# A change to a kernel

A Trainium2 kernel in Tile. Each change is traced through the code before it is run; then its result is given, and at the end why.

## The inputs

From the reference program:

~~~python
D_MODEL = 1024
BATCH = 1
SEQ = 1024
DEPTH = 2
N_A = max(1, DEPTH // 2)
N_B = DEPTH - N_A
D_CONV = D_MODEL
CONV_K = 3
N_HEADS = 16
HEAD_DIM = D_MODEL // N_HEADS
D_ATTN = N_HEADS * HEAD_DIM
Q_BLOCK = 128
EPS = 1e-6
kernel_name = "yoco_shortconv_stickbreaking_adaln"
_drawn_inputs = setup_inputs
def setup_inputs(seed: int = 0) -> dict:
    key = jax.random.key(seed)
    ks = jax.random.split(key, 20)
    D = D_MODEL
    nrm = lambda k, shape, s: jax.random.normal(k, shape, jnp.float32) * s
    return {
        "x": nrm(ks[0], (BATCH, SEQ, D), 1.0),
        "c": nrm(ks[1], (BATCH, D), 1.0),
        "a_mod_w": nrm(ks[2], (N_A, D, 3 * D), 0.02),
        "a_mod_b": nrm(ks[3], (N_A, 3 * D), 0.01),
        "a_norm_g": 1.0 + nrm(ks[4], (N_A, D), 0.02),
        "a_w_in": nrm(ks[5], (N_A, D, 4 * D_CONV), D ** -0.5),
        "a_conv_w": nrm(ks[6], (N_A, CONV_K, D_CONV), CONV_K ** -0.5),
        "a_w_out": nrm(ks[7], (N_A, D_CONV, D), D_CONV ** -0.5),
        "kv_mod_w": nrm(ks[8], (D, 2 * D), 0.02),
        "kv_mod_b": nrm(ks[9], (2 * D,), 0.01),
        "kv_norm_g": 1.0 + nrm(ks[10], (D,), 0.02),
        "w_kv": nrm(ks[11], (D, 2 * D_ATTN), D ** -0.5),
        "b_mod_w": nrm(ks[12], (N_B, D, 3 * D), 0.02),
        "b_mod_b": nrm(ks[13], (N_B, 3 * D), 0.01),
        "b_norm_g": 1.0 + nrm(ks[14], (N_B, D), 0.02),
        "b_w_qz": nrm(ks[15], (N_B, D, 2 * D_ATTN), D ** -0.5),
        "b_w_out": nrm(ks[16], (N_B, D_ATTN, D), D_ATTN ** -0.5),
        "final_norm_g": 1.0 + nrm(ks[17], (D,), 0.02),
    }
def setup_inputs(seed=0):
    import zlib
    import numpy as np
    out = dict(_drawn_inputs(seed))
    spreads = {}
    factors = {'a_mod_b': 3.91,
     'a_norm_g': 3.72,
     'kv_mod_b': 8.0,
     'kv_norm_g': 8.0,
     'b_mod_b': 8.0,
     'b_norm_g': 8.0,
     'final_norm_g': 2.885}
    for name, (base, spread) in spreads.items():
        noise = np.random.default_rng([zlib.crc32(name.encode()), seed]).standard_normal(out[name].shape)
        drawn = base * np.exp(spread * noise) if base else spread * noise
        out[name] = __import__('jax').numpy.asarray(drawn.astype(out[name].dtype))
    for name, factor in factors.items():
        out[name] = (out[name] * factor).astype(out[name].dtype)
    return out
~~~

## The kernel

This version passes the check below.

~~~python
import math
from contextlib import ExitStack
import concourse.bass as bass
import concourse.tile as tile
from concourse import mybir
from concourse._compat import with_exitstack
from concourse.masks import make_identity, make_upper_triangular
F32 = mybir.dt.float32
F32R = mybir.dt.float32r
AF = mybir.ActivationFunctionType
ALU = mybir.AluOpType
AX = mybir.AxisListType.X
P = 128
D = 1024
T = 1024
KT = D // P
HALF = 512
NH = T // HALF
DH = 64
NPAIR = 8
EPS = 1e-6
NSFX = 5
SPILL = NPAIR - 2
EARLY = 4
WARM = (6, 6, 3)
WARM_X = 8
REST = (0, 0, 4, 0, 0, 0, 0, 0)
CHUNKS = ((0, 512), (512, 768), (768, 1024))
C_C, C_AB, C_KVB, C_BB, C_AG, C_KVG, C_BG, C_FG, C_CW = 0, 8, 32, 48, 72, 80, 88, 96, 104
@with_exitstack
def decoder_kernel(ctx, tc, vecs, xT, a_mod, kv_mod, b_mod, w_in, w_out_a, w_kv, w_qz, w_out_b, outT):
    nc = tc.nc
    PSUM = bass.MemoryType.PSUM
    const = ctx.enter_context(tc.tile_pool(name="const", bufs=1))
    wpool = ctx.enter_context(tc.tile_pool(name="wpool", bufs=1))
    xk = ctx.enter_context(tc.tile_pool(name="xk", bufs=16))
    dram = ctx.enter_context(tc.tile_pool(name="dram", bufs=1, space=bass.MemoryType.DRAM))
    psum = ctx.enter_context(tc.tile_pool(name="psum", bufs=1, space=PSUM))
    PS_BUFS = {"mm": 2, "z": 2, "tr": 2, "o": 2}
    seq = [0]
    def ps_tile(tag):
        return psum.tile([P, HALF], F32, name=f"ps_{tag}", tag=tag, bufs=PS_BUFS[tag])
    def ps_any():
        tags = ("mm", "z", "tr")
        seq[0] += 1
        return ps_tile(tags[seq[0] % len(tags)])
    vec = const.tile([P, 128], F32, name="vec")
    nc.sync.dma_start(vec, vecs)
    ident = const.tile([P, P], F32, name="ident")
    make_identity(nc, ident)
    floor = const.tile([P, HALF + P], F32, name="floor")
    nc.gpsimd.memset(floor[:, :HALF], 0.0)
    make_upper_triangular(nc, floor[:, HALF:])
    minus = const.tile([P, 1], F32, name="minus")
    nc.gpsimd.memset(minus, -1.0)
    cs = const.tile([P, 8], F32, name="cs")
    nc.scalar.activation(cs, vec[:, C_C:C_C + 8], AF.Sigmoid)
    nc.vector.tensor_mul(cs, cs, vec[:, C_C:C_C + 8])
    one = const.tile([P, 1], F32, name="one")
    nc.gpsimd.memset(one, 1.0)
    x1_dram = dram.tile([KT, P, T], F32, name="x1_dram")
    og_dram = [dram.tile([NPAIR, P, T], F32, name=f"og_{part}") for part in ("hi", "lo")]
    def raw_tile():
        return wpool.tile([P, KT * P], F32, name="raw", tag="raw", bufs=3)
    def sum_groups(out, src):
        n = src.shape[1] // P
        for c0 in range(0, n, 4):
            w = min(4, n - c0)
            ps = ps_tile("o")
            for i in range(w):
                nc.tensor.transpose(ps[:, i * P:(i + 1) * P], src[:, (c0 + i) * P:(c0 + i + 1) * P], ident)
            nc.vector.tensor_reduce(out[:, c0:c0 + w], ps[:, :w * P].rearrange("p (n k) -> p n k", k=P), AX, ALU.add)
            yield slice(c0, c0 + w)
    def column_sums(out, src):
        for _ in sum_groups(out, src):
            pass
    def column_totals(terms, n):
        ps = ps_tile("o")[:, :n]
        for k, (src, factor) in enumerate(terms):
            for i in range(n):
                nc.tensor.matmul(ps[:, i:i + 1], lhsT=src[:, i * P:(i + 1) * P], rhs=factor,
                                 start=(k == 0 and i == 0), stop=(k == len(terms) - 1 and i == n - 1))
        return ps
    def gemv(w, part, stage=None):
        acc = tmp.tile([P, D], F32, name="gacc", tag="gacc", bufs=1)
        width = D if stage else HALF
        for kt in range(KT):
            for c0 in range(0, D, width):
                raw = stage() if stage else tmp.tile([P, HALF], F32, name="graw", tag="graw", bufs=3)
                nc.sync.dma_start(raw, w[kt * P:(kt + 1) * P, part * D + c0:part * D + c0 + width])
                sl = slice(c0, c0 + width)
                if kt == 0:
                    nc.vector.tensor_scalar(acc[:, sl], raw, cs[:, 0:1], None, op0=ALU.mult)
                else:
                    nc.vector.scalar_tensor_tensor(acc[:, sl], raw, cs[:, kt:kt + 1], acc[:, sl],
                                                   op0=ALU.mult, op1=ALU.add)
        return acc
    def warm(src, n):
        for _ in range(n):
            nc.tensor.matmul(ps_tile("z")[:, :P], lhsT=src[:, :P], rhs=src[:, :P], start=True, stop=True)
    def mod_vec(w, part, bias_col, name, stage=None, gain_col=None):
        acc = gemv(w, part, stage)
        s = const.tile([P, 8], F32, name="gsum", tag="gsum", bufs=2)
        v = const.tile([P, 8], F32, name=name)
        b0 = bias_col + 8 * part
        for c in sum_groups(s, acc):
            nc.vector.tensor_add(v[:, c], s[:, c], vec[:, b0 + c.start:b0 + c.stop])
            if gain_col is not None:
                nc.vector.scalar_tensor_tensor(v[:, c], v[:, c], 1.0, vec[:, gain_col + c.start:gain_col + c.stop],
                                               op0=ALU.add, op1=ALU.mult)
        return v
    def split(hi, lo, full, lo_eng):
        nc.scalar.activation(hi, full, AF.Copy)
        lo_eng.tensor_tensor(lo, full, hi.bitcast(F32), op=ALU.subtract)
    def load_weights(src, gain=None, hi_tag="whi", lo_tag="wlo", pool=None, bufs=2, stage=None, shift=None):
        raw = (stage or raw_tile)()
        nc.sync.dma_start(raw, src)
        hi = (pool or wpool).tile([P, KT * P], F32R, name="whi", tag=hi_tag, bufs=bufs)
        lo = (pool or wpool).tile([P, KT * P], F32R, name="wlo", tag=lo_tag, bufs=bufs)
        terms = raw if gain is None else scaled(raw, gain, shift)
        split(hi, lo, raw, nc.gpsimd)
        return terms, hi, lo
    def scaled(raw, gain, shift):
        terms = shift_terms(raw, shift)
        raw3 = raw.rearrange("p (k n) -> p k n", k=KT)
        nc.vector.tensor_tensor(raw3, raw3, gain.unsqueeze(2).broadcast_to([P, KT, P]), op=ALU.mult)
        return terms
    def shift_terms(raw, shift):
        acc = const.tile([P, P], F32, name="bacc", tag="bacc", bufs=3)
        nc.vector.tensor_scalar(acc, raw[:, 0:P], shift[:, 0:1], None, op0=ALU.mult)
        for kt in range(1, KT):
            nc.vector.scalar_tensor_tensor(
                acc, raw[:, kt * P:(kt + 1) * P], shift[:, kt:kt + 1], acc, op0=ALU.mult, op1=ALU.add)
        return acc
    def shift_bias(acc, tag):
        bias = const.tile([P, 1], F32, name="bias", tag="bias", bufs=8)
        ps = ps_tile(tag)
        nc.tensor.transpose(ps[:, :P], acc, ident)
        nc.vector.tensor_reduce(bias, ps[:, :P], AX, ALU.add)
        return bias
    def linear(ps, w, ah, al, sl, kts=range(KT)):
        hi, lo = w
        for kt in kts:
            wh, wl = hi[:, kt * P:(kt + 1) * P], lo[:, kt * P:(kt + 1) * P]
            nc.tensor.matmul(ps, lhsT=wh, rhs=ah[kt][:, sl], start=(kt == kts[0]), stop=False)
            nc.tensor.matmul(ps, lhsT=wh, rhs=al[kt][:, sl], start=False, stop=False)
            nc.tensor.matmul(ps, lhsT=wl, rhs=ah[kt][:, sl], start=False, stop=(kt == kts[-1]))
    def rms_columns(ssq, lo_t=0, hi_t=T, more=None, total=None):
        n = (hi_t - lo_t) // P
        v = const.tile([P, 8], F32, name="rv", tag="rv", bufs=2)[:, :n]
        y = const.tile([P, 8], F32, name="ry", tag="ry", bufs=2)[:, :n]
        t = const.tile([P, 8], F32, name="rt", tag="rt", bufs=2)[:, :n]
        if total is not None:
            pass
        elif more is None:
            column_sums(v, ssq[:, lo_t:hi_t])
            total = v
        else:
            total = column_totals([(ssq[:, lo_t:hi_t], one), (more, one)], n)
        nc.vector.tensor_scalar(v, total, 1.0 / D, EPS, op0=ALU.mult, op1=ALU.add)
        I32 = mybir.dt.int32
        nc.vector.tensor_scalar(t.bitcast(I32), v.bitcast(I32), 1, None, op0=ALU.arith_shift_right)
        nc.vector.tensor_scalar(y.bitcast(I32), t.bitcast(I32), -1.0, float(0x5F3759DF), op0=ALU.mult, op1=ALU.add)
        for _ in range(3):
            nc.vector.tensor_mul(t, y, y)
            nc.vector.scalar_tensor_tensor(t, t, -0.5, v, op0=ALU.mult, op1=ALU.mult)
            nc.vector.scalar_tensor_tensor(y, t, 1.5, y, op0=ALU.add, op1=ALU.mult)
        return y
    def row_block(y, c0, w):
        pb = ps_tile("o")
        for i in range(w):
            nc.tensor.transpose(pb[:, i * P:(i + 1) * P], y[:, c0 + i:c0 + i + 1].broadcast_to([P, P]), ident)
        return pb[:, :w * P]
    def rms_rows(y, rbc, lo_t=0, hi_t=T):
        n = (hi_t - lo_t) // P
        for c0 in range(0, n, 4):
            w = min(4, n - c0)
            nc.vector.tensor_copy(rbc[:, lo_t + c0 * P:lo_t + (c0 + w) * P], row_block(y, c0, w))
    def rms_scale(ssq, rbc, lo_t=0, hi_t=T):
        rms_rows(rms_columns(ssq, lo_t, hi_t), rbc, lo_t, hi_t)
    def halves():
        return [slice(h * HALF, (h + 1) * HALF) for h in range(NH)]
    papw = ExitStack()
    yk = papw.enter_context(tc.tile_pool(name="yk", bufs=16))
    tmp = papw.enter_context(tc.tile_pool(name="tmpa", bufs=1))
    def stile():
        return tmp.tile([P, HALF], F32, name="s", tag="s", bufs=10)
    rbc_a = const.tile([P, T], F32, name="rbc", tag="rbc", bufs=1)
    def ytile():
        return xk.tile([P, T], F32, name="stage", tag="xk")
    M_B, M_C, M_U, M_Z = 0, 1, 2, 3
    def gain_half(c, out):
        acc = tmp.tile([P, HALF], F32, name="hacc", tag="graw", bufs=3)
        cols = slice(D + c * HALF, D + (c + 1) * HALF)
        for kt in range(0, KT, 2):
            raw = ytile()
            nc.sync.dma_start(raw.rearrange("p (k n) -> p k n", k=2),
                              a_mod[kt * P:(kt + 2) * P, cols].rearrange("(k p) n -> p k n", p=P))
            for k, sl in enumerate(halves()):
                if kt + k == 0:
                    nc.vector.tensor_scalar(acc, raw[:, sl], cs[:, 0:1], None, op0=ALU.mult)
                else:
                    nc.vector.scalar_tensor_tensor(acc, raw[:, sl], cs[:, kt + k:kt + k + 1], acc,
                                                   op0=ALU.mult, op1=ALU.add)
            if c == 0 and kt // 2 < len(WARM):
                warm(raw, WARM[kt // 2])
            if kt + 2 < KT:
                yield
        column_sums(out, acc)
        b0 = C_AB + KT + 4 * c
        nc.vector.tensor_add(out, out, vec[:, b0:b0 + 4])
        nc.vector.scalar_tensor_tensor(out, out, 1.0, vec[:, C_AG + 4 * c:C_AG + 4 * c + 4], op0=ALU.add, op1=ALU.mult)
        yield
    gain_a = [const.tile([P, 4], F32, name=f"gain_a{c}") for c in range(2)]
    for _ in gain_half(0, gain_a[0]):
        pass
    rest = gain_half(1, gain_a[1])
    first = {M_C: load_weights(w_in[M_C * KT], stage=ytile)}
    xh, xl = [], []
    ssq = ps_tile("o")[:, :KT]
    for kt in range(KT):
        xr = ytile()
        nc.sync.dma_start(xr, xT[kt * P:(kt + 1) * P, :])
        if kt == 0:
            warm(xr, WARM_X)
        h = yk.tile([P, T], F32R, name="xh", tag="yk")
        l = yk.tile([P, T], F32R, name="xl", tag="yk")
        for sl in halves() if kt < 2 else (slice(0, T),):
            g = gain_a[kt // 4][:, kt % 4:kt % 4 + 1]
            nc.scalar.activation(h[:, sl], xr[:, sl], AF.Copy, scale=g)
            nc.vector.scalar_tensor_tensor(l[:, sl], xr[:, sl], g, h[:, sl].bitcast(F32), op0=ALU.mult, op1=ALU.subtract)
        xh.append(h)
        xl.append(l)
        if kt == 0:
            first[M_U] = load_weights(w_in[M_U * KT], stage=ytile)
        nc.scalar.activation(xr, xr, AF.Square)
        with tc.high_priority():
            for i in range(KT):
                nc.tensor.matmul(ssq[:, i:i + 1], lhsT=xr[:, i * P:(i + 1) * P], rhs=one,
                                 start=(kt == 0 and i == 0), stop=(kt == KT - 1 and i == KT - 1))
        if kt == 3:
            raw_b = ytile()
            nc.sync.dma_start(raw_b, w_in[M_B * KT])
        for _ in range(REST[kt]):
            next(rest)
        if kt == 3:
            hi_b, lo_b = (tmp.tile([P, 2 + T], F32R, name="wb", tag="v", bufs=2)[:, :T] for _ in range(2))
            split(hi_b, lo_b, raw_b, nc.gpsimd)
            first[M_B] = raw_b, hi_b, lo_b
    def lin(w):
        out = []
        for sl in halves():
            ps = ps_any()
            linear(ps, w, xh, xl, sl)
            out.append(ps)
        return out
    for m in (M_C, M_U):
        pss = lin(first[m][1:])
        first[m] = first[m][0], [stile() for _ in pss]
        for s, ps in zip(first[m][1], pss):
            nc.scalar.activation(s, ps, AF.Copy)
    with tc.high_priority():
        y_a = rms_columns(None, total=ssq)
        shift_a = mod_vec(a_mod, 0, C_AB, "shift_a", ytile)
        rms_rows(y_a, rbc_a)
    first[M_B] = first[M_B][0], lin(first[M_B][1:])
    def modulated(x, gain, rms, shift, hi, lo):
        nc.vector.scalar_tensor_tensor(x, x, gain, rms, op0=ALU.mult, op1=ALU.mult)
        nc.scalar.activation(hi, x, AF.Identity, bias=shift)
        nc.vector.scalar_tensor_tensor(lo, x, shift, hi.bitcast(F32), op0=ALU.add, op1=ALU.subtract)
    nh = [xk.tile([P, T], F32R, name="nh", tag="xk") for _ in range(KT)]
    nl = [xk.tile([P, T], F32R, name="nl", tag="xk") for _ in range(KT)]
    with tc.high_priority():
        for sl in halves():
            for kt in range(KT):
                x = stile()
                nc.sync.dma_start(x, xT[kt * P:(kt + 1) * P, sl])
                modulated(x, gain_a[kt // 4][:, kt % 4:kt % 4 + 1], rbc_a[:, sl], shift_a[:, kt:kt + 1],
                          nh[kt][:, sl], nl[kt][:, sl])
    PARTS = [("gate_a", a_mod, 2, C_AB, None), ("shift_kv", kv_mod, 0, C_KVB, None),
             ("gain_kv", kv_mod, 1, C_KVB, C_KVG), ("shift_b", b_mod, 0, C_BB, None),
             ("gain_b", b_mod, 1, C_BB, C_BG), ("gate_b", b_mod, 2, C_BB, None)]
    mods = {}
    def late(m):
        if m in first:
            raw, pss = first[m]
        else:
            w = load_weights(w_in[m * KT])
            raw, pss = w[0], lin(w[1:])
        out = []
        bias = shift_bias(shift_terms(raw, shift_a), "o")
        for sl, ps in zip(halves(), pss):
            s = ps if m in (M_C, M_U) else stile()
            nc.vector.tensor_mul(s, ps, rbc_a[:, sl])
            nc.scalar.activation(s, s, AF.Identity, bias=bias)
            out.append(s)
        return out
    def proj(m, j):
        if j == 0:
            return late(m)
        w = load_weights(w_in[m * KT + j])[1:]
        out = []
        for sl in halves():
            ps = ps_any()
            linear(ps, w, nh, nl, sl)
            out.append(ps)
        return out
    yh, yl = [], []
    for j in range(KT):
        def cw(i):
            c0 = C_CW + i * KT + j
            return vec[:, c0:c0 + 1]
        v = tmp.tile([P, 2 + T], F32, name="v", tag="v", bufs=2)
        nc.vector.memset(v[:, 0:2], 0.0)
        yh_j = yk.tile([P, T], F32R, name="yh", tag="yk")
        yl_j = yk.tile([P, T], F32R, name="yl", tag="yk")
        sc = proj(M_C, j)
        if j > 0:
            for h, ps in enumerate(sc):
                sc[h] = stile()
                nc.scalar.activation(sc[h], ps, AF.Copy)
        su = proj(M_U, j)
        if j == 0:
            ready = proj(M_B, 0), proj(M_Z, 0)
        cvs = []
        for h in range(NH):
            o = h * HALF
            nc.vector.tensor_mul(v[:, 2 + o:2 + o + HALF], su[h], sc[h])
            cv = stile()
            nc.scalar.activation(cv, v[:, 2 + o:2 + o + HALF], AF.Copy, scale=cw(2))
            nc.vector.scalar_tensor_tensor(cv, v[:, 1 + o:1 + o + HALF], cw(1), cv, op0=ALU.mult, op1=ALU.add)
            nc.vector.scalar_tensor_tensor(cv, v[:, o:o + HALF], cw(0), cv, op0=ALU.mult, op1=ALU.add)
            cvs.append(cv)
        sb = ready[0] if j == 0 else proj(M_B, j)
        for h in range(NH):
            nc.vector.tensor_mul(cvs[h], sb[h], cvs[h])
        sz = ready[1] if j == 0 else proj(M_Z, j)
        for h, sl in enumerate(halves()):
            sg = stile()
            nc.scalar.activation(sg, sz[h], AF.Sigmoid)
            nc.vector.tensor_mul(sg, sz[h], sg)
            nc.gpsimd.tensor_tensor(sg, sg, cvs[h], op=ALU.mult)
            split(yh_j[:, sl], yl_j[:, sl], sg, nc.gpsimd)
        yh.append(yh_j)
        yl.append(yl_j)
        if 2 <= j < 2 + len(PARTS):
            name, w, part, bcol, gcol = PARTS[j - 2]
            mods[name] = mod_vec(w, part, bcol, name, gain_col=gcol)
    rbc_b = const.tile([P, T], F32, name="rbc", tag="rbc", bufs=1)
    x1h = [xk.tile([P, T], F32R, name="x1h", tag="xk") for _ in range(KT)]
    x1l = [xk.tile([P, T], F32R, name="x1l", tag="xk") for _ in range(KT)]
    for sl in halves():
        ssq1 = tmp.tile([P, HALF], F32, name="ssq1", tag="graw", bufs=3)
        xs = []
        for j in range(KT):
            w = load_weights(w_out_a[j])[1:]
            xr = stile()
            xs.append(xr)
            nc.sync.dma_start(xr, xT[j * P:(j + 1) * P, sl])
            ps = ps_any()
            linear(ps, w, yh, yl, sl)
            nc.vector.scalar_tensor_tensor(xr, ps, mods["gate_a"][:, j:j + 1], xr, op0=ALU.mult, op1=ALU.add)
            nc.sync.dma_start(x1_dram[j, :, sl], xr)
            if j == 0:
                nc.scalar.activation(ssq1, xr, AF.Square)
            else:
                sq = tmp.tile([P, HALF], F32, name="sq1", tag="graw", bufs=3)
                nc.scalar.activation(sq, xr, AF.Square)
                nc.vector.tensor_add(ssq1, ssq1, sq)
        rms_scale(ssq1, rbc_b[:, sl], 0, HALF)
        for kt, x in enumerate(xs):
            nc.vector.tensor_mul(x, x, rbc_b[:, sl])
            split(x1h[kt][:, sl], x1l[kt][:, sl], x, nc.vector if sl.start and kt % 2 else nc.gpsimd)
        if sl.start == 0:
            def first_raw(raw, w, m):
                nc.sync.dma_start(raw, w)
                return raw, scaled(raw, mods["gain_" + m], mods["shift_" + m])
            firsts = [
                first_raw(tmp.tile([P, D], F32, name="raw1", tag="gacc", bufs=1), w_kv[0], "kv"),
                first_raw(tmp.tile([P, 2 + T], F32, name="raw1", tag="v", bufs=2)[:, :T], w_qz[0], "b"),
                first_raw(raw_tile(), w_kv[NPAIR], "kv")]
    def parts(raw, pool=wpool, tags=("whi", "wlo"), bufs=2):
        hi, lo = (pool.tile([P, KT * P], F32R, name=n, tag=t, bufs=bufs) for n, t in zip(("whi", "wlo"), tags))
        split(hi, lo, raw, nc.gpsimd)
        return hi, lo
    first_w = [parts(raw) for raw, _ in firsts[:2]]
    papw.close()
    att = ctx.enter_context(tc.tile_pool(name="att", bufs=1, reuse_waits="tile"))
    sfx = [att.tile([P, T + 1], F32, name=f"sfx{i}") for i in range(NSFX)]
    for t in sfx:
        nc.vector.memset(t[:, T:], 1.0)
    nrow = [0]
    vt = att.tile([P, 1 + HALF], F32, name="vt")
    def next_sfx():
        nrow[0] += 1
        return sfx[nrow[0] % NSFX]
    def prepared(src, gain, shift):
        terms, hi, lo = load_weights(src, gain, shift=shift)
        return with_bias((hi, lo), terms)
    def with_bias(w, terms):
        bias = []
        def late():
            if not bias:
                bias.append(shift_bias(terms, "mm"))
            return bias[0]
        return w, late
    def projected(w, sl, ps_get=lambda: ps_tile("mm")):
        ps = ps_get()
        linear(ps, w, x1h, x1l, sl)
        return ps
    def half(a):
        return slice(a * DH, (a + 1) * DH)
    def project_qkv(p):
        def qk_tile(name):
            return att.tile([P, T], F32R, name=name, tag="qk", bufs=10)
        def move(dst, src):
            nc.sync.dma_start(dst.bitcast(F32), src.bitcast(F32))
        def evacuate(src, bias, hi, lo):
            bias = bias()
            nc.scalar.activation(hi, src, AF.Identity, bias=bias)
            nc.vector.scalar_tensor_tensor(lo, src, bias, hi.bitcast(F32), op0=ALU.add, op1=ALU.subtract)
        A, B = half(0), half(1)
        kl = [qk_tile("kl") for _ in range(2)]
        kh = [qk_tile("kh") for _ in range(2)]
        def keys(sl, t, bias):
            evacuate(t, bias, kh[0][:, sl], kl[0][:, sl])
            for k in (kh, kl):
                move(k[1][A, sl], k[0][B, sl])
                move(k[1][B, sl], k[0][B, sl])
                move(k[0][B, sl], k[0][A, sl])
        qq = [qk_tile("qq") for _ in range(2)]
        def queries(sl, t, bias):
            ql = att.tile([P, HALF], F32, name="ql", tag="pt", bufs=2).bitcast(F32R)
            evacuate(t, bias, qq[0][:, sl], ql)
            move(qq[1][B, sl], qq[0][B, sl])
            move(qq[1][A, sl], ql[B])
            move(qq[0][B, sl], ql[A])
        vv = []
        def values(sl, src, bias):
            if sl.start == 0:
                nc.gpsimd.memset(vt[:, :1], 0.0)
            else:
                nc.gpsimd.tensor_copy(vt[:, :1], vt[:, HALF:])
            nc.scalar.activation(vt[:, 1:], src, AF.Identity, bias=bias())
            t = att.tile([P, HALF], F32, name="dv", tag="pt", bufs=2)
            nc.gpsimd.tensor_tensor(t, vt[:, :HALF], vt[:, 1:], op=ALU.subtract)
            ps = ps_tile("tr")
            for i in range(4):
                nc.tensor.transpose(ps[:, i * P:(i + 1) * P], t[:, i * P:(i + 1) * P], ident)
            v = att.tile([P, 4, 4, DH], F32R, name="vv", tag="vv", bufs=4)
            src = ps.rearrange("p (b a d) -> p b a d", b=4, a=2)
            nc.scalar.activation(v[:, :, 0::3, :], src, AF.Copy)
            nc.vector.tensor_tensor(v[:, :, 1:3, :], src, v[:, :, 0::3, :].bitcast(F32), op=ALU.subtract)
            vv.append(v)
        if p == 0:
            first_w.append(parts(firsts[2][0], att, ("vv", "vv"), 4))
            (kw, kb), (qw, qb), (vw, vb) = (with_bias(w, terms) for w, (_, terms) in zip(first_w, firsts))
            for sl in halves():
                keys(sl, projected(kw, sl, ps_any), kb)
                queries(sl, projected(qw, sl, ps_any), qb)
                values(sl, projected(vw, sl, ps_any), vb)
        else:
            kw, kb = prepared(w_kv[p], mods["gain_kv"], mods["shift_kv"])
            for sl in halves():
                keys(sl, projected(kw, sl), kb)
            qw, qb = prepared(w_qz[p], mods["gain_b"], mods["shift_b"])
            for sl in halves():
                queries(sl, projected(qw, sl), qb)
            vw, vb = prepared(w_kv[NPAIR + p], mods["gain_kv"], mods["shift_kv"])
            for sl in halves():
                values(sl, projected(vw, sl), vb)
        return [(kh[a], kl[a], qq[a]) for a in range(2)], vv
    SC = 1.0 / math.sqrt(DH)
    def attention(p, heads, vv):
        o = att.tile([P, T], F32, name="o", tag="o", bufs=2)
        for a in range(2):
            kh, kl, qq = heads[a]
            own, oth = half(a), half(1 - a)
            for g in range(4):
                if g % 2 == 0:
                    ops = ps_tile("o")
                ocol = (g % 2) * 2 * P
                first = True
                sf = [next_sfx() for _ in range(2)]
                for c in reversed(range(g // 2 + 1)):
                    c0 = c * HALF
                    rows = []
                    for r in range(2):
                        i = 2 * g + r
                        n = (i + 1) * P
                        w = min(HALF, n - c0)
                        qs = slice(i * P, (i + 1) * P)
                        zps = ps_tile("z")
                        nc.tensor.matmul(zps[:, :w], lhsT=qq[:, qs], rhs=kh[:, c0:c0 + w], start=True, stop=False)
                        nc.tensor.matmul(zps[:, :w], lhsT=qq[:, qs], rhs=kl[:, c0:c0 + w], start=False, stop=True)
                        s0 = T - n + c0
                        om = sf[r][:, s0:s0 + w]
                        nc.scalar.activation(om, zps[:, :w], AF.Sigmoid, scale=-SC)
                        rev = om[:, ::-1]
                        z0 = HALF + P - w if s0 + w == T else 0
                        nc.vector.tensor_tensor_scan(rev, rev, floor[:, z0:z0 + w][:, ::-1], sf[r][:, s0 + w:s0 + w + 1],
                                                     op0=ALU.mult, op1=ALU.max)
                        rows.append(om)
                    for jp in reversed(range(2 * c, min(2 * c + 2, g + 1))):
                        last = jp == g
                        w = 384 if last else 512
                        tp = ps_tile("tr")
                        blocks = [(2 * jp, 0), (2 * jp, 1)] + ([(2 * jp + 1, 1)] if last else [(2 * jp + 1, 0), (2 * jp + 1, 1)])
                        for s, (jb, r) in enumerate(blocks):
                            nc.tensor.transpose(tp[:, s * P:(s + 1) * P], rows[r][:, jb * P - c0:(jb + 1) * P - c0], ident)
                        ah = att.tile([P, HALF], F32R, name="ah", tag="ah", bufs=2)
                        al = att.tile([P, HALF], F32R, name="al", tag="al", bufs=2)
                        nc.scalar.activation(ah[:, :w], tp[:, :w], AF.Identity, bias=minus)
                        nc.vector.scalar_tensor_tensor(al[:, :w], tp[:, :w], -1.0, ah[:, :w].bitcast(F32),
                                                       op0=ALU.add, op1=ALU.subtract)
                        for jj in range(2):
                            jb = 2 * jp + jj
                            vs = vv[jb // 4][:, jb % 4, 2 * a:2 * a + 2, :].rearrange("p a d -> p (a d)")
                            if last and jj == 1:
                                rs, cols = slice(2 * P, 3 * P), slice(ocol + P, ocol + 2 * P)
                            else:
                                rs, cols = slice(jj * 2 * P, (jj + 1) * 2 * P), slice(ocol, ocol + 2 * P)
                            end = jp == 0 and jj == 1
                            nc.tensor.matmul(ops[:, cols], lhsT=vs, rhs=ah[:, rs], start=first, stop=False)
                            nc.tensor.matmul(ops[:, cols], lhsT=vs, rhs=al[:, rs], start=False, stop=end)
                            first = False
                if g % 2 == 1:
                    sl = slice((g // 2) * HALF, (g // 2 + 1) * HALF)
                    nc.scalar.activation(o[own, sl], ops[oth, :], AF.Copy)
                    nc.vector.tensor_add(o[own, sl], ops[own, :], o[own, sl])
        return o
    def silu_z(p):
        w, bias = prepared(w_qz[NPAIR + p], mods["gain_b"], mods["shift_b"])
        out = []
        for sl in halves():
            ps = projected(w, sl)
            t = att.tile([P, HALF], F32, name="sgb", tag="sz", bufs=3)
            nc.scalar.activation(t, ps, AF.Sigmoid, bias=bias())
            nc.vector.scalar_tensor_tensor(t, ps, bias(), t, op0=ALU.add, op1=ALU.mult)
            out.append((sl, t))
        return out
    def gate(p, o, pts):
        for sl, t in pts:
            nc.gpsimd.tensor_tensor(o[:, sl], o[:, sl], t, op=ALU.mult)
    cur = project_qkv(0)
    for p in range(NPAIR):
        o = attention(p, *cur)
        if p + 1 < NPAIR:
            sz = silu_z(p)
            gate(p, o, sz)
            if p < SPILL:
                for sl, t in sz:
                    nc.scalar.activation(t.bitcast(F32R), o[:, sl], AF.Copy)
                    nc.gpsimd.tensor_tensor(o[:, sl].bitcast(F32R), o[:, sl], t, op=ALU.subtract)
                    nc.sync.dma_start(og_dram[0][p, :, sl], t)
                    nc.sync.dma_start(og_dram[1][p, :, sl], o[:, sl])
            else:
                o_before = o
            cur = project_qkv(p + 1)
    sz = silu_z(NPAIR - 1)
    def og_split(full):
        h = xk.tile([P, T], F32R, name="oh", tag="xk")
        l = xk.tile([P, T], F32R, name="ol", tag="xk")
        split(h, l, full, nc.vector)
        oh.append(h)
        ol.append(l)
    def residual(j):
        x2 = att.tile([P, T], F32, name="x2", tag="qk", bufs=10)
        nc.sync.dma_start(x2, x1_dram[j])
        return x2
    def add_out(x2, j, sl, w, kts):
        ps = ps_any()[:, :sl.stop - sl.start]
        linear(ps, w, oh, ol, sl, kts)
        nc.vector.scalar_tensor_tensor(x2[:, sl], ps, mods["gate_b"][:, j:j + 1], x2[:, sl], op0=ALU.mult, op1=ALU.add)
    oh, ol = [], []
    ws = [load_weights(w_out_b[0])[1:]]
    for p in range(SPILL):
        for parts, src, name in ((oh, og_dram[0], "oh"), (ol, og_dram[1], "ol")):
            t = xk.tile([P, T], F32R, name=name, tag="xk")
            nc.sync.dma_start(t.bitcast(F32), src[p])
            parts.append(t)
    x2 = []
    for j in range(EARLY):
        if j > 0:
            ws.append(load_weights(w_out_b[j])[1:])
        x2.append(residual(j))
        for sl in halves():
            add_out(x2[j], j, sl, ws[j], range(SPILL))
    og_split(o_before)
    gate(NPAIR - 1, o, sz)
    og_split(o)
    last_w = {kt: load_weights(w_out_b[:, :, kt * P:(kt + 1) * P].rearrange("j p n -> p j n"))[1:]
              for kt in range(SPILL, KT)}
    ssq2 = att.tile([P, T], F32, name="ssq2", tag="o", bufs=2)
    rbc_c = const.tile([P, T], F32, name="rbc", tag="rbc", bufs=1)
    def squares(j, sl, keep=False):
        sq = None
        if j == 0:
            nc.scalar.activation(ssq2[:, sl], x2[j][:, sl], AF.Square)
        else:
            sq = att.tile([P, HALF], F32, name="sq2", tag="sz", bufs=3)[:, :sl.stop - sl.start]
            nc.scalar.activation(sq, x2[j][:, sl], AF.Square)
            if not keep:
                nc.vector.tensor_add(ssq2[:, sl], ssq2[:, sl], sq)
        nc.scalar.activation(x2[j][:, sl], x2[j][:, sl], AF.Copy, scale=vec[:, C_FG + j:C_FG + j + 1])
        return sq
    for j in range(EARLY):
        for sl in halves():
            ps = ps_any()
            k = slice(j * P, (j + 1) * P)
            for kt in range(SPILL, KT):
                hi, lo = last_w[kt]
                nc.tensor.matmul(ps, lhsT=hi[:, k], rhs=oh[kt][:, sl], start=(kt == SPILL), stop=False)
                nc.tensor.matmul(ps, lhsT=hi[:, k], rhs=ol[kt][:, sl], start=False, stop=False)
                nc.tensor.matmul(ps, lhsT=lo[:, k], rhs=oh[kt][:, sl], start=False, stop=(kt == KT - 1))
            nc.vector.scalar_tensor_tensor(x2[j][:, sl], ps, mods["gate_b"][:, j:j + 1], x2[j][:, sl],
                                           op0=ALU.mult, op1=ALU.add)
            squares(j, sl)
    def finish(sl):
        rms_scale(ssq2, rbc_c, sl.start, sl.stop)
        for j in range(KT):
            eng = nc.vector if j % 3 == 2 else nc.gpsimd
            eng.tensor_tensor(x2[j][:, sl], x2[j][:, sl], rbc_c[:, sl], op=ALU.mult)
            nc.sync.dma_start(outT[j * P:(j + 1) * P, sl], x2[j][:, sl])
    def finish_last(sl, sq):
        w = sl.stop - sl.start
        scale = row_block(rms_columns(ssq2, sl.start, sl.stop, sq), 0, w // P)
        for j in range(0, KT, 2):
            out = att.tile([P, 2, w], F32, name="out", tag=("ah", "al")[j // 2 % 2], bufs=2)
            for i in range(2):
                nc.vector.tensor_tensor(out[:, i], x2[j + i][:, sl], scale, op=ALU.mult)
            nc.sync.dma_start(outT[j * P:(j + 2) * P, sl].rearrange("(j p) t -> p j t", p=P), out)
    ws = {}
    for c, (a, b) in enumerate(CHUNKS):
        sl = slice(a, b)
        for j in range(EARLY, KT):
            if c == 0:
                ws[j] = load_weights(w_out_b[j], None, "vv", "vv", att, 4)[1:] if j >= KT - 2 else load_weights(w_out_b[j])[1:]
                x2.append(residual(j))
            add_out(x2[j], j, sl, ws[j], range(KT))
            sq = squares(j, sl, c == len(CHUNKS) - 1 and j == KT - 1)
        if c < len(CHUNKS) - 1:
            finish(sl)
        else:
            finish_last(sl, sq)
def kernel(**inputs):
    import numpy as np
    import concourse.bacc as bacc
    from concourse.bass_utils import run_bass_kernel_spmd
    g = {k: np.asarray(v) for k, v in inputs.items()}
    def cols(v):
        return v.reshape(-1, P).T
    def tiles(w):
        n = w.shape[1]
        return np.ascontiguousarray(w.reshape(KT, P, n // P, P).transpose(2, 1, 0, 3)).reshape(n // P, P, KT * P)
    vecs = np.concatenate([
        cols(g["c"]), cols(g["a_mod_b"]), cols(g["kv_mod_b"]), cols(g["b_mod_b"]), cols(g["a_norm_g"]),
        cols(g["kv_norm_g"]), cols(g["b_norm_g"]), cols(g["final_norm_g"]), cols(g["a_conv_w"]),
    ], axis=1)
    arrays = {
        "vecs": np.ascontiguousarray(vecs),
        "xT": np.ascontiguousarray(g["x"][0].T),
        "a_mod": np.ascontiguousarray(g["a_mod_w"][0]),
        "kv_mod": np.ascontiguousarray(g["kv_mod_w"]),
        "b_mod": np.ascontiguousarray(g["b_mod_w"][0]),
        "w_in": tiles(g["a_w_in"][0]),
        "w_out_a": tiles(g["a_w_out"][0]),
        "w_kv": tiles(g["w_kv"]),
        "w_qz": tiles(g["b_w_qz"][0]),
        "w_out_b": tiles(g["b_w_out"][0]),
    }
    nc = bacc.Bacc("TRN2", target_bir_lowering=False, num_devices=1)
    args = [nc.dram_tensor(k, a.shape, mybir.dt.from_np(a.dtype), kind="ExternalInput").ap()
            for k, a in arrays.items()]
    out = nc.dram_tensor("outT", (D, T), F32, kind="ExternalOutput").ap()
    with tile.TileContext(nc, schedule_with_timeline_sim=True) as tc:
        decoder_kernel(tc, *args, out)
    r = run_bass_kernel_spmd(nc, [arrays], core_ids=[0])
    return np.ascontiguousarray(r.results[0]["outT"].T)[None]
~~~

## The check

Each version is built for the chip and then run in the instruction-level simulator with its race detector on. The run must end, and the outputs must be finite and agree with the reference within bounds. A version can fail by a data race, a semaphore race, a deadlock, NaN or inf, wrong values, a read of memory that it has not written, or a refusal by the build. The simulator fills memory that was never written with NaN and refuses most reads of bytes that still belong to an earlier tile. Tile gives a tile its slot at its first write; tiles of one tag take their slots in the order in which the code first writes them, while other ready work may be reordered; a deadlock over slots is found when the kernel is built.

## Change 1, to the kernel above

~~~diff
--- before.py
+++ after.py
@@ -38,6 +38,7 @@
     psum = ctx.enter_context(tc.tile_pool(name="psum", bufs=1, space=PSUM))
     PS_BUFS = {"mm": 2, "z": 2, "tr": 2, "o": 2}
     seq = [0]
+    last = {}
     def ps_tile(tag):
         return psum.tile([P, HALF], F32, name=f"ps_{tag}", tag=tag, bufs=PS_BUFS[tag])
     def ps_any():
@@ -169,7 +170,7 @@
     def row_block(y, c0, w):
         pb = ps_tile("o")
         for i in range(w):
-            nc.tensor.transpose(pb[:, i * P:(i + 1) * P], y[:, c0 + i:c0 + i + 1].broadcast_to([P, P]), ident)
+            last["pe"] = nc.tensor.transpose(pb[:, i * P:(i + 1) * P], y[:, c0 + i:c0 + i + 1].broadcast_to([P, P]), ident)
         return pb[:, :w * P]
     def rms_rows(y, rbc, lo_t=0, hi_t=T):
         n = (hi_t - lo_t) // P
@@ -263,20 +264,24 @@
         y_a = rms_columns(None, total=ssq)
         shift_a = mod_vec(a_mod, 0, C_AB, "shift_a", ytile)
         rms_rows(y_a, rbc_a)
+    spread = last["pe"]
     first[M_B] = first[M_B][0], lin(first[M_B][1:])
     def modulated(x, gain, rms, shift, hi, lo):
         nc.vector.scalar_tensor_tensor(x, x, gain, rms, op0=ALU.mult, op1=ALU.mult)
         nc.scalar.activation(hi, x, AF.Identity, bias=shift)
-        nc.vector.scalar_tensor_tensor(lo, x, shift, hi.bitcast(F32), op0=ALU.add, op1=ALU.subtract)
+        last["row"] = nc.vector.scalar_tensor_tensor(lo, x, shift, hi.bitcast(F32), op0=ALU.add, op1=ALU.subtract)
     nh = [xk.tile([P, T], F32R, name="nh", tag="xk") for _ in range(KT)]
     nl = [xk.tile([P, T], F32R, name="nl", tag="xk") for _ in range(KT)]
     with tc.high_priority():
         for sl in halves():
             for kt in range(KT):
                 x = stile()
-                nc.sync.dma_start(x, xT[kt * P:(kt + 1) * P, sl])
+                last["load"] = nc.sync.dma_start(x, xT[kt * P:(kt + 1) * P, sl])
                 modulated(x, gain_a[kt // 4][:, kt % 4:kt % 4 + 1], rbc_a[:, sl], shift_a[:, kt:kt + 1],
                           nh[kt][:, sl], nl[kt][:, sl])
+            if sl.start == 0:
+                first_rows = last["row"]
+    last_rows, last_load = last["row"], last["load"]
     PARTS = [("gate_a", a_mod, 2, C_AB, None), ("shift_kv", kv_mod, 0, C_KVB, None),
              ("gain_kv", kv_mod, 1, C_KVB, C_KVG), ("shift_b", b_mod, 0, C_BB, None),
              ("gain_b", b_mod, 1, C_BB, C_BG), ("gate_b", b_mod, 2, C_BB, None)]
@@ -286,12 +291,15 @@
             raw, pss = first[m]
         else:
             w = load_weights(w_in[m * KT])
-            raw, pss = w[0], lin(w[1:])
+            with tc.issue_after(spread.ins):
+                raw, pss = w[0], lin(w[1:])
         out = []
-        bias = shift_bias(shift_terms(raw, shift_a), "o")
+        with tc.issue_after(last_rows.ins):
+            bias = shift_bias(shift_terms(raw, shift_a), "o")
         for sl, ps in zip(halves(), pss):
             s = ps if m in (M_C, M_U) else stile()
-            nc.vector.tensor_mul(s, ps, rbc_a[:, sl])
+            with tc.issue_after(first_rows.ins):
+                nc.vector.tensor_mul(s, ps, rbc_a[:, sl])
             nc.scalar.activation(s, s, AF.Identity, bias=bias)
             out.append(s)
         return out
@@ -345,7 +353,8 @@
         yl.append(yl_j)
         if 2 <= j < 2 + len(PARTS):
             name, w, part, bcol, gcol = PARTS[j - 2]
-            mods[name] = mod_vec(w, part, bcol, name, gain_col=gcol)
+            with tc.issue_after(last_load.ins), tc.issue_after(last_rows.ins):
+                mods[name] = mod_vec(w, part, bcol, name, gain_col=gcol)
     rbc_b = const.tile([P, T], F32, name="rbc", tag="rbc", bufs=1)
     x1h = [xk.tile([P, T], F32R, name="x1h", tag="xk") for _ in range(KT)]
     x1l = [xk.tile([P, T], F32R, name="x1l", tag="xk") for _ in range(KT)]
~~~

### Trace

**Step 1. The hunks in order.**
- `last = {}` is a Python dict; it touches no memory.
- `row_block`: `last["pe"]` records the latest transpose into the PSUM tag "o".
- After `rms_rows(y_a, rbc_a)`: `spread` keeps the last of those transposes. `modulated` records its final VectorE instruction. The `nh`/`nl` loop records its load and keeps `first_rows` (end of half 0), `last_rows` and `last_load`.
- `late`: the M_Z `lin` goes behind `spread`; `shift_bias(shift_terms(raw, shift_a), "o")` goes behind `last_rows`; the `rbc_a` multiply goes behind `first_rows`.
- `mod_vec` for `PARTS` at j = 2..7 goes behind `last_load` and `last_rows`.
No shape, tag or bufs count changes; only ordering edges are added.

**Step 2. Names.** Does any other `last` clobber the dict? `attention` assigns `last = jp == g`, which is local to that function; `row_block` and `modulated` only subscript the outer one. `last["pe"]` is first set by `rms_rows(y_a, rbc_a)`, which runs before `spread = last["pe"]`: `rms_columns(None, total=ssq)` never calls `row_block`, but `rms_rows` does, for c0 = 0 and 4. `first_rows` is assigned at the end of the first half, when `sl.start == 0`. All names exist before use.

**Step 3. What an edge does.** `issue_after(ins)` adds an edge to `ins` from each traced instruction on the engine of `ins`. `last_rows` and `first_rows` are `nc.vector.scalar_tensor_tensor`, so VectorE instructions in those blocks are held. `spread` is on TensorE, so the M_Z matmuls are held. `last_load` is on the sync queue, so the `mod_vec` loads are held.

**Step 4. The `spread` edge.** Could the M_Z `lin` matmuls, held behind the transpose, be needed by it? The transpose needs `y_a`, hence `ssq`, and an "o" slot. `ssq` is read by `rms_columns`; the "o" tiles of `mod_vec` are read by its reduction. None needs M_Z. The edge points back in the code to something independent of it.

**Step 5. What `last_rows` needs.** `last_rows` is the write `lo` = `nl[7][:, 512:1024]`, the sixteenth `modulated`. It needs `nl[7]` to have a slot, and VectorE must have passed the earlier rows too, since that queue is FIFO by the Trainium skill's PSUM page. The tiles are `nh` and `nl`, each `xk.tile(..., tag="xk")`, eight of each. The pool is `xk` with `bufs=16`. All sixteen are first written during half 0, in the order nh[0], nl[0], nh[1], nl[1], ..., nh[7], nl[7], and all are live at once, because `proj` reads them for j ≥ 1. Hence every one of the 16 slots must be free of earlier tiles before nl[7] gets its own.

**Step 6. Who else holds xk slots then?** `ytile()` also takes tag "xk". Its users:
- `gain_half` raws: released after their VectorE multiplies and the `warm` matmuls, all traced earlier and unheld.
- `xr` of the eight kt trips: released after the `ssq` matmuls.
- `mod_vec(a_mod, 0, C_AB, "shift_a", ytile)`: eight stages, released after `gemv`.
- `first[M_C] = load_weights(w_in[M_C * KT], stage=ytile)`: with `gain is None`, `terms = raw`, so the xk tile itself is returned as the first element.
- `first[M_U]`, likewise.
- `raw_b = ytile()`, kept as `first[M_B] = raw_b, hi_b, lo_b`.

The rebindings `first[m] = first[m][0], [...]` and `first[M_B] = first[M_B][0], lin(...)` keep those raws. So three xk tiles survive past the `nh`/`nl` loop.

**Step 7. When do the three raws die?** Their later reader is in `late`: `raw, pss = first[m]`, then `shift_bias(shift_terms(raw, shift_a), "o")`. `shift_terms` reads `raw[:, 0:P]` through `raw[:, 7*P:8*P]` on `nc.vector`. That is the last access, so the slot release of each raw depends on it.

Before the change, those VectorE instructions needed only `raw`, `shift_a` and a `bacc` slot of three. They could run while the `nh`/`nl` writes waited, and so hand over the three slots. `bacc` has three buffers and three raws use it, with the transpose in `shift_bias` as the reader.

**Step 8. The same with the edge.** By hand: 16 slots less 3 raws leaves 13. First trip kt = 0: nh[0], nl[0] take slots 1 and 2. Middle trip kt = 3: slots 7 and 8. kt = 5: 11 and 12. kt = 6: nh[6] takes slot 13; nl[6] is the fourteenth and finds none free. It waits for the release of a raw, M_C's being the first in code.

The release of M_C's raw needs its `shift_terms` reads. These are VectorE instructions inside `with tc.issue_after(last_rows.ins)`, hence behind `last_rows`. `last_rows` writes `nl[7]`, behind nl[6] in the order of the tag. So nl[6] waits on the raw's release, which waits on `shift_terms`, which waits on `last_rows`, which waits on nl[6] and nl[7].

**Step 9. Does anything open the cycle?** Could the choice of slot matter? Any free-pool or rotating choice leaves the three raws live, and sixteen tiles do not fit in thirteen slots. Could half 1 come first? `last_rows` still writes `nl[7]`, which needs a slot of its own with fifteen others live. Could `nh`/`nl` be released early? Their readers are the `linear` calls at j = 1 to 7, in M_C, M_U, M_B and M_Z; those follow, and they need all eight K tiles. Is the edge dropped because it is NoSync? It is still an issue-order edge on one in-order queue. Is the edge on another engine? Both ends are `nc.vector`. The cycle stands.

**Step 10. The other holds.** The `first_rows` edge has the same trouble, since it is the half-0 write of `nl[7]`; it holds the `rbc_a` multiply, which releases no xk slot itself. The "s" tag has 10 slots, four held by M_C and M_U, leaving six for the sixteen `x` tiles, each freed by its own `modulated`; with slots taken from a free pool this alone would be fine. The `PARTS` edges at j ≥ 2 come after all rows and hold nothing the rows need.

**Step 11. Weighing.** No operand, engine or bank changes, so values and legality are untouched. The one fault is the cycle of Step 8, independent of schedule: `shift_terms` of the M_C, M_U and M_B raws held behind `last_rows`, while `last_rows` needs the xk slots those raws occupy. The forecast is a deadlock over slots, found when the kernel is built.

Verdict before the run: it deadlocks (chance of passing: 4 in 100).

### Result

The version deadlocked.

~~~text
DeadlockException: Deadlock detected!
Tile nl_580 (needed by I-616, InstTensorScalarPtr from kernel.py::272) is waiting for a slot of tag 'xk' of pool 'xk' (bufs=16); all of that tag's slots are held by nh_566, nh_567, nh_568, nh_569, nh_570, nh_571, nh_572, nl_574, nl_575, nl_576, nl_577, nl_578, nl_579, stage_156, stage_187, stage_274.
Tile v_1074 (needed by I-1075, InstMemset from kernel.py::322) is waiting for a slot of tag 'v' (without tag= or offset=, a tile's tag is its name) of pool 'tmpa' (bufs=2); all of that tag's slots are held by v_662, v_818.
Tile graw_1340 (needed by I-1341, InstDMACopy from kernel.py::91) is waiting for a slot of tag 'graw' (without tag= or offset=, a tile's tag is its name) of pool 'tmpa' (bufs=3); all of that tag's slots are held by graw_1331, graw_1334, graw_1337.
Tile whi_950 (needed by I-952, InstActivation from kernel.py::114) is waiting for a slot of tag 'whi' (without tag= or offset=, a tile's tag is its name) of pool 'wpool' (bufs=2); all of that tag's slots are held by whi_824, whi_884.
Tile raw_1078 (needed by I-1079, InstDMACopy from kernel.py::118) is waiting for a slot of tag 'raw' (without tag= or offset=, a tile's tag is its name) of pool 'wpool' (bufs=3); all of that tag's slots are held by raw_1006, raw_719, raw_948.
Tile ps_tr_888 (needed by I-889, InstMatmult from kernel.py::146) is waiting for a slot of tag 'tr' of pool 'psum' (bufs=2); all of that tag's slots are held by ps_tr_516, ps_tr_750.
Tile ps_mm_913 (needed by I-914, InstMatmult from kernel.py::146) is waiting for a slot of tag 'mm' of pool 'psum' (bufs=2); all of that tag's slots are held by ps_mm_541, ps_mm_828.
If the tiles on a line above must be live at the same time, raise bufs= for their tag or give some of them another tag.
  line 685, in kernel: with tile.TileContext(nc, schedule_with_timeline_sim=True) as tc:
~~~

## Trying a fix

Step 8 found this fault. On the xk line, nl_580 is nl[6]; the holders are seven nh, six nl and three stage tiles, 16 of bufs=16. The stages are the M_C, M_U and M_B raws. Their shift_terms must run before last_rows; only M_Z, whose raw lies in wpool, can keep that hold.

~~~diff
--- before.py
+++ after.py
@@ -295,6 +295,9 @@
                 raw, pss = w[0], lin(w[1:])
         out = []
-        with tc.issue_after(last_rows.ins):
+        if m in first:
             bias = shift_bias(shift_terms(raw, shift_a), "o")
+        else:
+            with tc.issue_after(last_rows.ins):
+                bias = shift_bias(shift_terms(raw, shift_a), "o")
         for sl, ps in zip(halves(), pss):
             s = ps if m in (M_C, M_U) else stile()
~~~

The three raws' shift_terms need only shift_a and the three bacc slots, so they can release xk for nl[6], nh[7] and nl[7]. M_Z takes a fourth bacc after those reads and holds no xk tile. Its last_rows hold, the spread hold and the first_rows multiplies feed nothing that the rows need; six s slots serve the x tiles. No buffer is added. A later hidden slot wait from the PARTS edges is the remaining, smaller risk. Chance of passing: 86 in 100.

The patched version passed the check.

The run confirms that freeing the M_C, M_U and M_B reads cures the deadlock, with the `spread`, `first_rows` and `PARTS` edges and M_Z's hold in place; no edge was tested alone, and the patched version was not run on a chip. It gives up the hold on three of the four `late` shift terms. Holding only their reductions, after an unheld `shift_terms`, is another place to mend, untested.

## Why change 1 failed

The rule that decides the case comes from the code and from Tile giving a tile its slot at its first write: an instruction that frees a slot must not be ordered behind one that needs that slot. The message does not name the edge. Before the change the same reads carried no edge and could free the raws while the rows waited. The `first_rows` edge stays, on a multiply that reads no `xk` tile.

On a chip. The build stops while the instructions are being ordered, so no program exists and nothing reaches a chip.

The trace in hindsight. Steps 7 and 8 decided it. One clause is false: Step 10 opens by saying that the `first_rows` edge has the same trouble. Its target does wait for the slot of `nl[7]`, but the multiply that it holds frees no `xk` slot, so this edge closes no cycle, and the patched version keeps it. A reason in Step 5 is also wrong: that the VectorE queue is FIFO does not show that the earlier rows have passed, because the queue keeps the order of issue, and Tile may reorder ready work before that. What the cycle needs is the order of first writes within tag "xk", which puts `nl[6]` before `nl[7]`. The result settles Step 9's doubts: the edge was honoured during ordering, and no slot choice or early release opened the cycle. The pass of the patched version, which keeps the `first_rows`, `spread` and `PARTS` edges, agrees with Step 4 and the rest of Step 10: these block nothing the rows need.

To carry over. When a change orders instructions behind another one, list the tiles whose release is thereby held. Then check whether the instruction waited for, or anything that it waits for in turn, such as an earlier first write of its tag, needs a slot that only those tiles can give up.
